# A change to a kernel

A Trainium2 kernel in Tile. Each change is traced through the code before it is run; then its result is given, and at the end why.

## The inputs

From the reference program:

~~~python
D_MODEL = 1024
BATCH = 1
SEQ = 1024
DEPTH = 1
GRID_W = 64
CTX_LEN = 256
N_HEADS = 8
QK_NOPE_DIM = 64
QK_ROPE_DIM = 32
V_HEAD_DIM = 64
QK_DIM = QK_NOPE_DIM + QK_ROPE_DIM
Q_LORA_RANK = 384
KV_LORA_RANK = 256
ROPE_BASE = 10000.0
Q_BLOCK = 128
LRU_WIDTH = 1280
LRU_BLOCKS = 10
LRU_BLOCK_W = LRU_WIDTH // LRU_BLOCKS
LRU_CONV_W = 4
LRU_C = 8.0
FFN_DIM = 2816
FFN_CONV_W = 3
EPS = 1e-6
OFF_KV = Q_LORA_RANK
OFF_KR = OFF_KV + KV_LORA_RANK
OFF_XB = OFF_KR + QK_ROPE_DIM
OFF_YB = OFF_XB + LRU_WIDTH
OFF_G = OFF_YB + LRU_WIDTH
IN_DIM = OFF_G + 2 * D_MODEL
kernel_name = "hybrid_mla_rglru_convffn_dit_block"
~~~

The reference program's inputs, by name, type and shape:

~~~text
x: float32 [1, 1024, 1024]
c: float32 [1, 1024]
ctx: float32 [1, 256, 1024]
c_ctx: float32 [1024]
w_mod: float32 [1, 1024, 6144]
b_mod: float32 [1, 6144]
norm1_g: float32 [1, 1024]
w_in: float32 [1, 1024, 5280]
b_gate: float32 [1, 2048]
q_norm_g: float32 [1, 384]
kv_norm_g: float32 [1, 256]
w_uq: float32 [1, 384, 768]
w_ukv: float32 [1, 256, 1024]
w_o_attn: float32 [1, 512, 1024]
lru_conv_w: float32 [1, 4, 1280]
lru_conv_b: float32 [1, 1280]
lru_w_a: float32 [1, 2, 10, 128, 128]
lru_b_a: float32 [1, 2, 1280]
lru_w_x: float32 [1, 2, 10, 128, 128]
lru_b_x: float32 [1, 2, 1280]
lru_lambda: float32 [1, 2, 1280]
w_o_lru: float32 [1, 1280, 1024]
w_out: float32 [1, 1024, 1024]
norm2_g: float32 [1, 1024]
w_up: float32 [1, 1024, 5632]
ffn_conv_w: float32 [1, 3, 2816]
ffn_conv_b: float32 [1, 2816]
w_down: float32 [1, 2816, 1024]
final_g: float32 [1024]
~~~

## The kernel

This version passes the check below. Parts that the changes do not touch are left out, as marked.

~~~python
from contextlib import ExitStack
import numpy as np
import concourse.bass as bass
import concourse.tile as tile
from concourse import bass_isa, mybir
from concourse.masks import make_identity
F32 = mybir.dt.float32
F32R = mybir.dt.float32r
AF = mybir.ActivationFunctionType
OP = mybir.AluOpType
PSUM = bass.MemoryType.PSUM
RED = bass_isa.ReduceOp
P = 128
D = 1024
T = 1024
C = 256
A = T + C
KT = D // P
H = 8
QK = 96
NOPE = 64
VD = 64
QL = 384
KVL = 256
W = 1280
NB = W // P
F = 2816
NF = F // P
GW = 64
EPS = 1e-6
SCALE = QK ** -0.5
SEGS = ((0, 512), (512, 512), (1024, 256))
M_KV, M_Q, M_XB, M_YB, M_GL = 0, 2, 5, 15, 25
_VECS = [
# ... lines 35 to 38 left out
_VOFF = {}
# ... lines 40 to 43 left out
NV = _n
class Block:
    def __init__(self, tc, a, out, dump=None, stop=99):
        self.tc, self.nc, self.a, self.out = tc, tc.nc, a, out
        self.dump = dump
        self.stop = stop
        self.uid = 0
    def name(self, s):
        self.uid += 1
        return f"{s}_{self.uid}"
    def split(self, src, hi, lo):
        self.nc.scalar.activation(hi, src, AF.Copy)
        self.nc.vector.tensor_tensor(lo, src, hi.bitcast(F32), op=OP.subtract)
    def fetch(self, src, n=D):
        raw = self.wp.tile([P, D], F32, tag="wraw", bufs=3, name=self.name("wraw"))
        self.nc.sync.dma_start(raw[:, :n], src)
        return raw
    def ahead(self, by=3000):
        return self.tc.high_priority(by)
    def load_w(self, src, n=D, raw=None):
        with self.ahead():
            return self._load_w(src, n, raw)
    def _load_w(self, src, n, raw):
        raw = self.fetch(src, n) if raw is None else raw
        hi = self.wp.tile([P, D], F32R, tag="whi", bufs=self.spare, name=self.name("whi"))
        lo = self.wp.tile([P, D], F32R, tag="wlo", bufs=self.spare, name=self.name("wlo"))
        self.split(raw[:, :n], hi[:, :n], lo[:, :n])
        return hi, lo
    def product(self, outs, wts, nk):
        nc = self.nc
        for k in range(nk):
            for j, (wp, rp) in enumerate(((0, 0), (0, 1), (1, 0))):
                for ps, rhs in outs:
                    nc.tensor.matmul(ps, wts(k, wp), rhs(k, rp),
                                     start=(k == 0 and j == 0), stop=(k == nk - 1 and j == 2))
    def vec(self, key, j=0):
        o, _ = _VOFF[key]
        return self.vecs[:, o + j:o + j + 1]
    def run(self):
        tc, nc, a = self.tc, self.nc, self.a
        dt = lambda s, n: tc.dram_tile(s, F32, name=n)
        self.qn_d = [dt([P, 2, T], f"qnd{j}") for j in range(4)]
        self.qr_d = [dt([P, 2, T], f"qrd{j}") for j in range(2)]
        self.k_d = [dt([P, 2, A], f"kd{j}") for j in range(4)]
        self.kr_d = dt([32, 2, A], "krd")
        self.v_d = [dt([P, 2, H, P], f"vd{b}") for b in range(A // P // 2)]
        self.lru_d = [dt([P, 2, T], f"lrud{n}") for n in range(NB)]
        self.gl_d = [dt([P, T], f"gld{n}") for n in range(16)]
        self.yb_d = [dt([P, T], f"ybd{n}") for n in range(KT)]
        self.x2_d = [dt([P, D], f"x2d{n}") for n in range(T // P)]
        self.sum_d = [dt([1, T], f"sumd{h}") for h in range(H - 1)]
        self.inv_d = [dt([1, T], f"invd{h}") for h in range(H - 1)]
        self.mod_d = [dt([1, D], f"modd{n}") for n in range(4)]
        self.ao_d = [dt([P, T], f"aod{n}") for n in range(4)]
        with ExitStack() as ctx:
            pool = lambda n, **k: tc.tile_pool(name=n, bufs=1, reuse_waits="tile", **k)
# ... lines 100 to 103 left out
            self.vecs = cp.tile([P, NV], F32, name="vecs")
            nc.sync.dma_start(self.vecs, a["vecs"])
            self.ident = cp.tile([P, P], F32, name="ident")
            make_identity(nc, self.ident)
            self.ones = cp.tile([P, 1], F32, name="ones")
            nc.vector.memset(self.ones, 1.0)
            self.eps = cp.tile([P, 1], F32, name="eps")
            nc.vector.memset(self.eps, EPS)
            with pool("h", side="right") as hp:
                self.big = lambda n, dt=F32R: hp.tile([P, T], dt, tag="big", bufs=2 * NB, name=n)
# ... lines 114 to 142 left out
    def hrhs(self, g):
        return lambda k, p: self.h[p][k][g]
    def start(self):
# ... lines 146 to 148 left out
        mod = cp.tile([P, 2, KT, 2], F32, name="mod1")
        amp = cp.tile([P, KT, 2], F32, name="amp1")
        cs = cp.tile([P, KT, 2], F32, name="cs")
# ... lines 152 to 155 left out
        with self.pool("st", side="right") as sp:
            wms, xs = [], []
            def mod_load(k):
                wms.append(sp.tile([P, KT, 2 * P], F32, tag="wm", bufs=4, name=f"wm{k}"))
                nc.sync.dma_start(wms[k], a["wmod1"][k])
            def row_load(t):
                xs.append(sp.tile([P, D], F32, tag="x", bufs=A // P, name=f"x{t}"))
                nc.sync.dma_start(xs[t], a["x"][t * P:(t + 1) * P, :] if t < T // P else a["ctx"][t * P - T:(t + 1) * P - T, :])
            def mod_chunk(k):
                zt = pp.tile([P, 3 * 512], F32, tag="z", bufs=2, name=f"modps{k}")
                ps, pt = zt[:2, :2 * P], zt[:, 512:516].rearrange("p (a b) -> p a b", a=2)
                for q in range(KT):
                    nc.tensor.matmul(ps, cs[:, q, :], wms[k][:, q, :], start=(q == 0), stop=(q == KT - 1))
                row = sp.tile([2, 2 * P], F32, tag="modrow", bufs=2, name=f"modrow{k}")
                nc.vector.tensor_copy(row, ps)
                for s in range(2):
                    nc.tensor.transpose(pt[:, s, :], row[:, s * P:(s + 1) * P], self.ident[:2, :2])
                nc.vector.tensor_scalar(mod[:, 0, k, :], pt[:, 0, :], self.vec("bsh1", k), None, op0=OP.add)
                nc.vector.tensor_scalar(mod[:, 1, k, :], pt[:, 1, :], self.vec("bsc1", k), 1.0, op0=OP.add, op1=OP.add)
                nc.vector.tensor_scalar(amp[:, k, :], mod[:, 1, k, :], self.vec("n1", k), None, op0=OP.mult)
            def rows(t):
                r = self.rowscale(sp, xs[t], self.stage("junk"))
                nc.vector.tensor_scalar(xs[t], xs[t], r, None, op0=OP.mult)
            def cols(g, k):
                c0, n = SEGS[g]
                j = 0 if g < 2 else 1
                ps = self.fp.tile([P, 512], F32, tag="f", bufs=2, name=f"tp{g}_{k}")
                for t in range(n // P):
                    nc.tensor.transpose(ps[:, t * P:(t + 1) * P], xs[c0 // P + t][:, k * P:(k + 1) * P], self.ident)
                self.modsplit(ps[:, :n], amp[:, k, j:j + 1], mod[:, 0, k, j:j + 1],
                              self.h[0][k][g], self.h[1][k][g], n)
# ... lines 187 to 200 left out
    def rowscale(self, pool, xt, junk):
        nc = self.nc
        ss = pool.tile([P, 1], F32, tag="ss", bufs=4, name=self.name("ss"))
        nc.scalar.activation(junk, xt, AF.Square, accum_out=ss)
        sd = pool.tile([P, 1], F32, tag="sd", bufs=4, name=self.name("sd"))
        nc.scalar.activation(sd, ss, AF.Sqrt, bias=self.eps, scale=1.0 / D)
        r = pool.tile([P, 1], F32, tag="rs", bufs=4, name=self.name("rs"))
        nc.vector.reciprocal(r, sd)
        return r
    def modsplit(self, ps, amp, sh, hi, lo, n):
        nc = self.nc
        tmp = self.stage("mtmp")
        nc.scalar.activation(tmp[:, :n], ps, AF.Identity, bias=sh, scale=amp)
        nc.vector.tensor_copy(hi, tmp[:, :n])
        nc.vector.tensor_tensor(lo, tmp[:, :n], hi.bitcast(F32), op=OP.subtract)
    def zproj(self, pp, m, nseg, raw=None):
        hi, lo = self.load_w(self.a["wz"][m], raw=raw)
        w = lambda k, p: (hi if p == 0 else lo)[:, k * P:(k + 1) * P]
        ps = pp.tile([P, 3 * 512], F32, tag="z", bufs=2, name=self.name("z"))
        outs = [(ps[:, c0:c0 + n], self.hrhs(g)) for g, (c0, n) in enumerate(SEGS[:nseg])]
        self.product(outs, w, KT)
        return ps
    def latent(self, sp, tag, j, nt, m, n, g_key, raw=None):
        nc = self.nc
        ps = self.zproj(self.pp, m + j, 3 if n == A else 2, raw)[:, :n]
        hi = sp.tile([P, n], F32R, tag=tag + "hi", bufs=nt, name=self.name(tag + "hi"))
        lo = sp.tile([P, n], F32R, tag=tag + "lo", bufs=nt, name=self.name(tag + "lo"))
        g = self.vec(g_key, j)
        nc.scalar.activation(hi, ps, AF.Copy, scale=g)
        nc.vector.scalar_tensor_tensor(lo, ps, g, hi.bitcast(F32), op0=OP.mult, op1=OP.subtract)
        s = sp.tile([P, A], F32, tag="sq", bufs=2, name=self.name("sq"))[:, :n]
        nc.scalar.activation(s, ps, AF.Square)
        return (hi, lo), s
    def norms(self, sp, sq, n, width):
        nc = self.nc
        m = n // P
        ps = self.fp.tile([P, 512], F32, tag="f", bufs=2, name=self.name("sums"))
        for j in range(m):
            nc.tensor.matmul(ps[:, j:j + 1], sq[:, j * P:(j + 1) * P], self.ones, start=True, stop=True)
        r = sp.tile([P, m], F32, name=self.name("r"))
        nc.scalar.activation(r, ps[:, :m], AF.Sqrt, bias=self.eps, scale=1.0 / width)
        nc.vector.reciprocal(r, r)
        ps = self.pp.tile([P, 3 * 512], F32, tag="z", bufs=2, name=self.name("norms"))
        for j in range(m):
            nc.tensor.matmul(ps[:, j * P:(j + 1) * P], r[:, j:j + 1].to_broadcast([P, P]), self.ident,
                             start=True, stop=True)
        rows = sp.tile([P, A], F32, tag="rb", bufs=1, name=self.name("rb"))[:, :n]
        nc.scalar.activation(rows, ps[:, :n], AF.Copy)
        return r, rows
    def latents(self):
        nc, a, pp = self.nc, self.a, self.pp
        half = A // 2
        with self.pool("lat") as sp:
            rings = ["stg"]
            def slot(i=[0]):
                i[0] += 1
                tag = rings[i[0] // 2 % len(rings)]
                return sp.tile([P, 2, half], F32R, tag=tag, bufs=2, name=self.name(tag))
            def store(src, dest, n, rows=P, by=None):
                for c0 in range(0, n, n // 2):
                    cut = slice(c0, c0 + n // 2)
                    x = src[:, cut]
                    if by is not None:
                        x = self.stage("nk")[:, :n // 2]
                        nc.vector.tensor_tensor(x, src[:, cut], by[:, cut], op=OP.mult)
                    st = slot()[:rows, :, :n // 2]
                    self.split(x, st[:, 0, :], st[:, 1, :])
                    nc.gpsimd.dma_start(dest[:, :, cut], st.bitcast(F32))
            kn, ks = zip(*[self.latent(sp, "k", j, 2, M_KV, A, "kvg", self.early[j]) for j in range(2)])
            nc.vector.tensor_tensor(ks[0], ks[0], ks[1], op=OP.add)
            cos = sp.tile([P, T], F32, name="cos")
            sin = sp.tile([P, T], F32, name="sin")
            nc.sync.dma_start(cos, a["cos"])
            nc.sync.dma_start(sin, a["sin"])
            rw = self.wp.tile([P, KT, 32], F32, tag="wraw", bufs=3, name="krraw")
            nc.sync.dma_start(rw, a["wkr"])
            rhl = self.wp.tile([P, KT, 96], F32R, tag="whi", bufs=self.spare, name="krw")
            nc.vector.memset(rhl[:, :, 64:96].bitcast(F32), 0.0)
            self.split(rw, rhl[:, :, 0:32], rhl[:, :, 32:64])
            ps = pp.tile([P, 3 * 512], F32, tag="z", bufs=2, name="krps")
            for k in range(KT):
                for p in range(2):
                    for g, (c0, n) in enumerate(SEGS):
                        nc.tensor.matmul(ps[:96, c0:c0 + n], rhl[:, k, :], self.hrhs(g)(k, p),
                                         start=(k == 0 and p == 0), stop=(k == KT - 1 and p == 1))
            kr = sp.tile([P, A], F32, tag="sq", bufs=2, name="kr")[:32]
            nc.scalar.activation(kr, ps[32:64, :A], AF.Copy)
            nc.vector.tensor_tensor(kr, kr, ps[0:32, :A], op=OP.add)
            self.rope(kr[:, :T], 32, cos, sin, self.stage("rot"))
            store(kr, self.kr_d, A, 32)
            kr_, kb = self.norms(sp, ks[0], A, KVL)
            uk = self.load_w(a["wuk"])
            qn, qs = [], None
            for j in range(4):
                if j < 3:
                    t, s = self.latent(sp, "q", j, 3, M_Q, T, "qg")
                    qn.append(t)
                    if qs is None:
                        qs = s
# ... lines 300 to 302 left out
                ps = pp.tile([P, 3 * 512], F32, tag="z", bufs=2, name=self.name("z"))
                outs = [(ps[:, c0:c0 + n], lambda k, p, c0=c0, n=n: kn[k][p][:, c0:c0 + n]) for c0, n in SEGS]
                self.product(outs, w, 2)
                store(ps[:, :A], self.k_d[j], A, by=kb)
            uv = self.load_w(a["wuv"])
            for b in range(A // P // 2):
                zp = pp.tile([P, 3 * 512], F32, tag="z", bufs=2, name=self.name("vps"))
                for t in range(2):
# ... lines 311 to 313 left out
                    self.product([(ps, lambda k, p: uv[p][:, k * 512:(k + 1) * 512])], sel, 2)
                    st = slot().rearrange("p a b -> p (a b)")[:, :H * P]
                    vt = st.rearrange("p (a e c) -> p a e c", a=4, e=2)
                    pv = ps.rearrange("p (a e c) -> p a e c", a=4, e=2)
                    r = kr_[:, i:i + 1]
                    for e in range(2):
                        hi = vt[:, :, e, 64 * e:64 * e + 64]
                        lo = vt[:, :, e, 64 - 64 * e:128 - 64 * e]
                        nc.scalar.activation(hi, pv[:, :, e, :], AF.Copy, scale=r)
                        nc.vector.scalar_tensor_tensor(lo, pv[:, :, e, :], r, hi.bitcast(F32), op0=OP.mult, op1=OP.subtract)
                    nc.gpsimd.dma_start(self.v_d[b][:, t], st.rearrange("p (a c) -> p a c", a=H).bitcast(F32))
                if b == 0:
                    _, qb = self.norms(sp, qs, T, QL)
                    rings.append("sq")
                if b % 2 == 0:
                    self.fill(b // 2 + 1)
            for i, j in enumerate((4, 0, 1, 5, 2, 3)):
# ... lines 331 to 333 left out
                ps = pp.tile([P, 3 * 512], F32, tag="z", bufs=2, name=self.name("z"))
                outs = [(ps[:, c0:c0 + n], lambda k, p, c0=c0, n=n: qn[k][p][:, c0:c0 + n]) for c0, n in SEGS[:2]]
                self.product(outs, w, 3)
                if j < 4:
                    store(ps[:, :T], self.qn_d[j], T, by=qb)
                else:
                    z = self.stage("zr")
                    nc.vector.tensor_tensor(z, ps[:, :T], qb, op=OP.mult)
                    self.rope(z, P, cos, sin, self.stage("rot"))
                    store(z, self.qr_d[j - 4], T)
    def rope(self, z, n, cos, sin, sw):
        nc = self.nc
        nc.vector.stream_shuffle(sw[:n], z, [(i + 16) % 32 for i in range(32)])
        nc.vector.tensor_tensor(sw[:n], sw[:n], sin[:n], op=OP.mult)
        nc.vector.tensor_tensor(z, z, cos[:n], op=OP.mult)
        nc.vector.tensor_tensor(z, z, sw[:n], op=OP.add)
    def lru(self):
# ... lines 351 to 355 left out
        e = cp.tile([P, n2], F32, name="sp_e")
        z = cp.tile([P, n2], F32, name="sp_z")
        z2 = cp.tile([P, n2], F32, name="sp_z2")
        sp4 = cp.tile([P, n2], F32, name="sp4")
        sp8 = cp.tile([P, n2], F32, name="sp8")
# ... lines 361 to 376 left out
        with self.pool("lru") as sp:
            late = self.late_mod(sp)
            T5 = lambda tag, n, dt=F32, bufs=1: sp.tile([P, A], dt, tag=tag, bufs=bufs, name=self.name(n))
            for b in range(NB):
                ps = self.zproj(pp, M_XB + b, 3)
                xc = T5("xc", "xc")
                cw = lambda k: self.vec("cw", 4 * b + k)
                for c0, n in ((0, T), (T, C)):
                    s, d = ps[:, c0:c0 + n], xc[:, c0:c0 + n]
                    nc.scalar.activation(d, s, AF.Identity, bias=self.vec("cb", b), scale=cw(2))
                    nc.vector.scalar_tensor_tensor(d[:, 2:], s[:, :n - 2], cw(0), d[:, 2:], op0=OP.mult, op1=OP.add)
# ... lines 388 to 392 left out
                gy = sp.tile([P, T], F32, tag="gy", bufs=1, name=self.name("gy"))
                nc.scalar.activation(gy, ps[:, :T], AF.Gelu_apprx_tanh)
                graw = sp.tile([P, 4, P], F32, tag="graw", bufs=1, name=self.name("graw"))
                nc.sync.dma_start(graw, a["wg"][b])
                ghi = sp.tile([P, 4, P], F32R, tag="ghi", bufs=1, name=self.name("ghi"))
                glo = sp.tile([P, 4, P], F32R, tag="glo", bufs=1, name=self.name("glo"))
                self.split(graw, ghi, glo)
                st = []
                for d in range(2):
                    res = []
                    for x in range(2):
                        pg = pp.tile([P, 3 * 512], F32, tag="z", bufs=2, name=self.name("g"))
                        outs = [(pg[:, c0:c0 + n], lambda k, p, c0=c0, n=n: (xh if p == 0 else xl)[:, c0:c0 + n])
                                for c0, n in SEGS]
                        self.product(outs, lambda k, p: (ghi if p == 0 else glo)[:, 2 * d + x, :], 1)
                        t = T5(("ta", "tb")[x], "gate", bufs=2)
                        nc.scalar.activation(t, pg[:, :A], AF.Sigmoid, bias=self.vec(("ba", "bx")[x], 2 * b + d))
                        res.append(t)
                    nc.vector.tensor_tensor(res[1], res[1], xc, op=OP.mult)
                    st.append(res)
                    next(late, None)
                for d in range(2):
                    r = st[d][0]
                    s = T5("tc", "s", bufs=2)
                    i = 2 * b + d
# ... lines 418 to 420 left out
                    nc.vector.tensor_scalar(r, s, -1.0, 1.0, op0=OP.mult, op1=OP.add)
                    nc.vector.scalar_tensor_tensor(s, s, 2.0, s, op0=OP.subtract, op1=OP.mult)
                    st[d].append(s)
                for d in range(2):
                    av, u, s = st[d]
                    nc.scalar.activation(s, s, AF.Sqrt, scale=-1.0)
                    nc.vector.tensor_tensor(u, u, s, op=OP.mult)
# ... lines 428 to 433 left out
                    next(late, None)
                hf, hb = st[0][2], st[1][2]
                nc.vector.tensor_tensor(hf[:, :T], hf[:, :T], hb[:, :T], op=OP.add)
                nc.vector.tensor_tensor(gy, gy, hf[:, :T], op=OP.mult)
                so = sp.tile([P, 2, T], F32R, tag="lo", bufs=1, name=self.name("lruo"))
                self.split(gy, so[:, 0, :], so[:, 1, :])
                nc.gpsimd.dma_start(self.lru_d[b], so.bitcast(F32))
                self.fill(3 + (b + 1) * 9 // NB if b < NB - 1 else 16)
            for _ in late:
                pass
    def attention(self):
        tc, nc, a = self.tc, self.nc, self.a
        sp, pp = self.ap, self.app
        QC = 256
        NT = A // P
        N = H * (T // QC)
        B5 = range(NT // 2)
        neg = sp.tile([P, P], F32R, name="neg")
        nc.vector.memset(neg.bitcast(F32), -1.0 / 64)
        oacc = pp.tile([P, 2, QC], F32, name="oacc")
        kv = {}
        class Rows:
            pass
        def heads(h):
            kts, vts = [], []
            for b in B5:
                kt = sp.tile([QK, 2, 2 * P], F32R, tag="k", bufs=10, name=f"k{h}_{b}")
                cols = slice(2 * P * b, 2 * P * (b + 1))
                nc.sync.dma_start(kt[:NOPE].bitcast(F32), self.k_d[h // 2][NOPE * (h % 2):NOPE * (h % 2 + 1), :, cols])
                nc.sync.dma_start(kt[NOPE:].bitcast(F32), self.kr_d[:, :, cols])
                kts.append(kt)
            for b in B5:
                vt = sp.tile([P, 2, P], F32R, tag="v", bufs=10, name=f"v{h}_{b}")
                nc.sync.dma_start(vt.bitcast(F32), self.v_d[b][:, :, h, :])
                vts.append(vt)
            kv[h] = kts, vts
        def rows(i):
            r = Rows()
            r.i, r.h, r.c = i, i // (T // QC), i % (T // QC)
            r.e = r.h % 2
            if r.c == 0:
                heads(r.h)
            r.k, r.v = kv[r.h]
            r.q = sp.tile([QK, 2, QC], F32R, tag="q", bufs=3, name=f"q{i}")
            cols = slice(r.c * QC, (r.c + 1) * QC)
            nc.sync.dma_start(r.q[:NOPE].bitcast(F32), self.qn_d[r.h // 2][NOPE * r.e:NOPE * (r.e + 1), :, cols])
            nc.sync.dma_start(r.q[NOPE:].bitcast(F32), self.qr_d[r.h // 4][32 * (r.h % 4):32 * (r.h % 4 + 1), :, cols])
            r.mx = sp.tile([P, 2, QC], F32, tag="mx", bufs=1, name=f"mx{i}")
            r.s, r.p, r.ph, r.pl = [], [], [], []
            return r
        def score(r, b):
            s = pp.tile([P, 2, QC], F32, tag="s", bufs=5, name=f"s{r.i}_{b}")
            for j in range(2):
                for i, (kp, qp) in enumerate(((0, 0), (0, 1), (1, 0))):
                    nc.tensor.matmul(s[:, j, :], r.k[b][:, kp, j * P:(j + 1) * P], r.q[:, qp, :],
                                     start=(j == 0 and i == 0), stop=False, skip_group_check=True)
            r.s.append(s)
        def peak(r, b):
            if b == 0:
                nc.scalar.activation(r.mx, r.s[0], AF.Copy)
            else:
                nc.vector.tensor_tensor(r.mx, r.s[b], r.mx, op=OP.max)
        def peak_all(r):
            r.m = sp.tile([P, QC], F32, tag="m", bufs=2, name=f"m{r.i}")
            nc.vector.tensor_tensor(r.m, r.mx[:, 0, :], r.mx[:, 1, :], op=OP.max)
            nc.gpsimd.partition_all_reduce(r.m, r.m, P, RED.max)
        def peak_parts(r):
            r.mf = sp.tile([P, QC], F32R, tag="mf", bufs=2, name=f"mf{r.i}")
            nc.vector.tensor_copy(r.mf, r.m)
            nc.vector.tensor_tensor(r.mf[64:], r.m[64:], r.mf[64:].bitcast(F32), op=OP.subtract)
        def less_peak(r, b):
            nc.tensor.matmul(r.s[b], neg, r.mf.unsqueeze(1).to_broadcast([P, 2, QC]), start=False, stop=True,
                             skip_group_check=True)
        def weight(r, b):
            p = sp.tile([P, 2, QC], F32, tag="p", bufs=5, name=f"p{r.i}_{b}")
            nc.scalar.activation(p, r.s[b], AF.Exp, scale=SCALE)
            r.p.append(p)
        def upper(r, b):
            t = sp.tile([P, 2, QC], F32R, tag="ph", bufs=5, name=f"ph{r.i}_{b}")
            nc.scalar.activation(t, r.p[b], AF.Copy)
            r.ph.append(t)
        def lower(r, b):
            t = sp.tile([P, 2, QC], F32R, tag="pl", bufs=5, name=f"pl{r.i}_{b}")
            nc.vector.tensor_tensor(t, r.p[b], r.ph[b].bitcast(F32), op=OP.subtract)
            r.pl.append(t)
        def add_a(r):
            r.acc = sp.tile([P, 2, QC], F32, tag="acc", bufs=1, name=f"acc{r.i}")
            nc.vector.tensor_tensor(r.acc, r.p[0], r.p[1], op=OP.add)
        def add_b(r):
            r.acb = sp.tile([P, 2, QC], F32, tag="acb", bufs=1, name=f"acb{r.i}")
            nc.gpsimd.tensor_tensor(r.acb, r.p[2], r.p[3], op=OP.add)
            nc.gpsimd.tensor_tensor(r.acb, r.acb, r.p[4], op=OP.add)
        def add_all(r):
            nc.vector.tensor_tensor(r.acc, r.acc, r.acb, op=OP.add)
            r.sm = sp.tile([P, QC], F32, tag="sm", bufs=2, name=f"sm{r.i}")
            nc.vector.tensor_tensor(r.sm, r.acc[:, 0, :], r.acc[:, 1, :], op=OP.add)
            nc.gpsimd.partition_all_reduce(r.sm, r.sm, P, RED.add)
            if r.h < H - 1:
                nc.sync.dma_start(self.sum_d[r.h][:, r.c * QC:(r.c + 1) * QC], r.sm[0:1])
        def value(r, b):
            r.o = oacc[:, r.i % 2, :]
            for j in range(2):
                for i, pt in enumerate((r.ph, r.pl)):
                    nc.tensor.matmul(r.o, r.v[b][:, j, :], pt[b][:, j, :],
                                     start=(b == 0 and j == 0 and i == 0), stop=(b == NT // 2 - 1 and j == 1 and i == 1),
                                     skip_group_check=True)
        def out_a(r):
            r.own, oth = slice(64 * r.e, 64 * r.e + 64), slice(64 - 64 * r.e, 128 - 64 * r.e)
            r.ao = sp.tile([P, QC], F32, tag="ao", bufs=2, name=f"ao{r.i}")
            nc.scalar.activation(r.ao[r.own], r.o[oth], AF.Copy)
        def out_b(r):
            o = r.ao[r.own]
            nc.vector.tensor_tensor(o, r.o[r.own], o, op=OP.add)
            if r.h < H - 1:
                nc.sync.dma_start(self.ao_d[r.h // 2][r.own, r.c * QC:(r.c + 1) * QC], o)
        def divide(r):
            cols = slice(r.c * QC, (r.c + 1) * QC)
            o = r.ao[r.own]
            nc.vector.reciprocal(r.sm[r.own], r.sm[r.own])
            if r.i < N - 1:
                nc.vector.tensor_tensor(o, o, r.sm[r.own], op=OP.mult)
                nc.gpsimd.dma_start(self.ao_d[r.h // 2][r.own, cols], o)
            else:
                nc.vector.tensor_tensor(raw[r.h // 2][r.own, cols], o, r.sm[r.own], op=OP.mult)
        def invert(r):
            if r.h < H - 1 and r.c == T // QC - 1:
                spread = lambda d: d.rearrange("o (p q) -> (o p) q", p=P)
                rs = sp.tile([P, T // P], F32, tag="rs", bufs=2, name=f"rs{r.h}")
                nc.sync.dma_start(rs, spread(self.sum_d[r.h]))
                nc.vector.reciprocal(rs, rs)
                nc.sync.dma_start(spread(self.inv_d[r.h]), rs)
        raw, inv = [], []
        def outputs_load():
            for j in range(4):
                raw.append(self.big(f"raw{j}", F32))
                inv.append(self.big(f"inv{j}", F32))
            for j in range(4):
                if j < 3:
                    nc.sync.dma_start(raw[j], self.ao_d[j])
                else:
                    nc.sync.dma_start(raw[j][:VD], self.ao_d[j][:VD])
                for e in range(2 if j < 3 else 1):
                    nc.sync.dma_start(inv[j][VD * e:VD * (e + 1)], self.inv_d[2 * j + e].to_broadcast([VD, T]))
            self.at = [(self.big(f"ah{j}"), self.big(f"al{j}")) for j in range(4)]
        def outputs(j):
            n = P if j < 3 else VD
            nc.vector.tensor_tensor(raw[j][:n], raw[j][:n], inv[j][:n], op=OP.mult)
        FIRST, LAST = 1, N - 0.5
        upto = lambda x: min(max(0, int(KT * 60 * (x - FIRST) / (LAST - FIRST))), KT * 60)
        lt, raws, parts, hold = self.lt, {}, {}, {}
        def project_f(m, j):
            if m < KT:
                raws[m, j] = self.fetch(a["wol"][m][:, 5 * P * j:5 * P * (j + 1)], 5 * P)
        def project_w(m, j):
            parts[m, j] = self._load_w(None, 5 * P, raws.pop((m, j)))
            project_f(m + 1, j)
        def project(u):
            m, v, q = u // 60, u // 15 % 4, u % 15
            j, g = v // 2, (v in (1, 2)) ^ (m % 2)
            if u % 60 == 0:
                hold["gb"] = self.stage("gb")
                nc.sync.dma_start(hold["gb"], self.gl_d[KT + m])
                hold["st"] = self.stage("yb")
            if j == 0 and q == 0:
                hold[g] = self.fp.tile([P, 512], F32, tag="f", bufs=2, name=f"f{u}")
            f = hold[g]
            hi, lo = parts[m, j]
            k, (wp, rp) = q // 3, ((0, 0), (0, 1), (1, 0))[q % 3]
            nc.tensor.matmul(f, (hi, lo)[wp][:, k * P:(k + 1) * P], lt[5 * j + k][rp][:, g * 512:(g + 1) * 512],
                             start=(j == 0 and q == 0), stop=(j == 1 and q == 14))
            if q < 14:
                return
            if j == 1:
                cut = slice(g * 512, (g + 1) * 512)
                d, gb = hold["st"][:, cut], hold["gb"][:, cut]
                after.append(lambda: nc.scalar.activation(d, f, AF.Copy))
                after.append(lambda: nc.gpsimd.tensor_tensor(d, d, gb, op=OP.mult))
            if v == 3:
                st = hold["st"]
                after.append(lambda: nc.gpsimd.dma_start(self.yb_d[m], st))
            if v % 2 == 1 and m + 1 < KT:
                after.append(lambda: project_w(m + 1, j))
        after = []
        share = lambda x, y: [project(u) for u in range(upto(x), upto(y))]
        with tc.manual_schedule(engines={mybir.EngineType.PE, mybir.EngineType.Activation, mybir.EngineType.DVE,
                                         mybir.EngineType.Pool}):
            cur = rows(0)
            def recurrence(lo, hi):
                for n in range(lo, hi):
                    for p in range(2):
                        t = self.lt[n][p] = self.big(f"l{n}_{p}")
                        tc.keep_in_program_order(nc.sync.dma_start(t.bitcast(F32), self.lru_d[n][:, p, :]))
            recurrence(0, 2)
            for b in B5:
                score(cur, b)
                peak(cur, b)
            project_f(0, 0)
            project_f(0, 1)
            project_w(0, 0)
            peak_all(cur)
            project_w(0, 1)
            peak_parts(cur)
            old = None
            waiting = []
            for i in range(N):
                new = rows(i + 1) if i + 1 < N else None
                if i < 3:
                    recurrence((2, 5, 8)[i], (5, 8, NB)[i])
                for b in B5:
                    less_peak(cur, b)
                if old is not None:
                    add_all(old)
                    out_b(old)
                    waiting.append(old)
                for b in (0, 1, 2):
                    weight(cur, b)
                if new is not None:
                    score(new, 0)
                    peak(new, 0)
                for b in (3, 4):
                    weight(cur, b)
                if new is not None:
                    for b in B5[1:]:
                        score(new, b)
                        peak(new, b)
                add_b(cur)
                if new is not None:
                    peak_all(new)
                for b in B5:
                    upper(cur, b)
                    lower(cur, b)
                while after:
                    after.pop(0)()
                share(i, i + 1)
                for b in B5:
                    value(cur, b)
                if new is not None:
                    peak_parts(new)
                if i == N - 1:
                    outputs(2)
                    outputs(3)
                add_a(cur)
                out_a(cur)
                if old is not None and old.h == H - 1:
                    divide(old)
                if len(waiting) > 1:
                    invert(waiting.pop(0))
                old, cur = cur, new
                if i == N - 3:
                    outputs_load()
                if i == N - 2:
                    outputs(0)
                    outputs(1)
            while after:
                after.pop(0)()
            add_all(old)
            nc.gpsimd.dma_start(raw[3][VD:, :T - QC], self.ao_d[3][VD:, :T - QC])
            out_b(old)
            for j in range(3):
                self.split(raw[j], *self.at[j])
            divide(old)
            self.split(raw[3], *self.at[3])
    def stage(self, n):
        return self.wp.tile([P, T], F32, tag="st", bufs=2, name=self.name(n))
    def fill(self, upto):
        nc = self.nc
        for m in range(self.gl_next, upto):
            hi, lo = self.load_w(self.a["wz"][M_GL + m])
            st = self.stage("gst")
            for g in range(2):
                ps = self.fp.tile([P, 512], F32, tag="f", bufs=2, name=self.name("f"))
                self.product([(ps, self.hrhs(g))], lambda k, p: (hi if p == 0 else lo)[:, k * P:(k + 1) * P], KT)
                nc.scalar.activation(st[:, g * 512:(g + 1) * 512], ps, AF.Sigmoid,
                                     bias=self.vec("bga" if m < 8 else "bgb", m % 8))
            nc.gpsimd.dma_start(self.gl_d[m], st)
        self.gl_next = max(upto, self.gl_next)
    def late_mod(self, sp):
        nc, a, tc = self.nc, self.a, self.tc
        for v in range(4):
            acc = sp.tile([P, D], F32, tag="macc", bufs=2, name=f"macc{v}")
            for k in range(KT):
                w = sp.tile([P, D], F32, tag="mw", bufs=2, name=f"mw{v}_{k}")
                nc.gpsimd.dma_start(w, a["wmod2"][v, k])
                if k == 0:
                    i = nc.vector.tensor_scalar(acc, w, self.cs[:, 0, 0:1], None, op0=OP.mult)
# ... lines 719 to 721 left out
                yield
            nc.gpsimd.partition_all_reduce(acc, acc, P, RED.add)
            bm = sp.tile([P, D], F32, tag="mw", bufs=2, name=f"bm{v}")[:1]
            nc.gpsimd.dma_start(bm, a["rows"][v:v + 1])
            nc.gpsimd.tensor_tensor(acc[:1], acc[:1], bm, op=OP.add)
            nc.gpsimd.dma_start(self.mod_d[v], acc[:1])
    def merge(self):
        tc, nc, a = self.tc, self.nc, self.a
        pp = self.dpp
        m2 = lambda dt, n: self.mp.tile([P, KT, 512], dt, tag="m2", bufs=4, name=n)
        self.g1r, self.g2r = (self.mp.tile([P, D], F32, name=f"g{v}r") for v in range(2))
        with self.pool("mrg", side="right") as sp:
            ld = lambda n: sp.tile([P, D], F32, tag="ld", bufs=4, name=n)
            at = self.at
            first = self.fetch(a["woa"][0], 4 * P)
            self.stage("place")
            nc.gpsimd.dma_start(self.g1r, self.mod_d[0].to_broadcast([P, D]))
            nc.gpsimd.dma_start(self.g2r, self.mod_d[3].to_broadcast([P, D]))
            self.late = self.mp.tile([P, 2 * KT], F32, name="mod2")
            for v in (1, 2):
                nc.gpsimd.dma_start(self.late[:, (v - 1) * KT:v * KT], self.mod_d[v].rearrange("o (k p) -> p (o k)", p=P))
            mg = [m2(F32, f"mg{g}") for g in range(2)]
            for m in range(KT):
                hi, lo = self.load_w(a["woa"][m], 4 * P, None if m else first)
                ps = pp.tile([P, T], F32, tag="z", bufs=3, name=f"ya{m}")
                outs = [(ps[:, c0:c0 + n], lambda k, p, c0=c0, n=n: at[k][p][:, c0:c0 + n]) for c0, n in SEGS[:2]]
                self.product(outs, lambda k, p: (hi if p == 0 else lo)[:, k * P:(k + 1) * P], 4)
                ga, yb = ld(f"ga{m}"), ld(f"yb{m}")
                nc.sync.dma_start(ga, self.gl_d[m])
                nc.sync.dma_start(yb, self.yb_d[m])
                nc.vector.tensor_tensor(ga, ga, ps, op=OP.mult)
                for g in range(2):
                    c = slice(g * 512, (g + 1) * 512)
                    nc.vector.tensor_tensor(mg[g][:, m, :], ga[:, c], yb[:, c], op=OP.add)
            wt = []
            for k in range(KT):
                raw = self.fetch(a["wout"][k])
                ts = (self.big(f"woh{k}"), self.big(f"wol{k}"))
                self.split(raw, *ts)
                wt.append(ts)
            o = _VOFF["n2"][0]
            amp = self.cp.tile([P, KT], F32, name="amp2")
            nc.vector.scalar_tensor_tensor(amp, self.late[:, KT:], 1.0, self.vecs[:, o:o + KT], op0=OP.add, op1=OP.mult)
            self.h2 = []
            for g in range(2):
                xs = []
                for t4 in range(4):
                    t = 4 * g + t4
                    ms = [self.wp.tile([P, KT, P], F32R, tag=("whi", "wlo")[p], bufs=self.spare, name=f"ms{p}_{t}") for p in range(2)]
# ... lines 771 to 774 left out
                    ps = pp.tile([P, D], F32, tag="z", bufs=3, name=f"yo{t}")
# ... lines 776 to 785 left out
                for k in range(KT):
                    ps = self.fp.tile([P, 512], F32, tag="f", bufs=2, name=f"tq{g}_{k}")
# ... lines 788 to 791 left out
    def ffn(self):
# ... lines 793 to 795 left out
        with self.pool("ffn", side="right") as sp:
            x2 = []
            for t in range(nt):
                xt = sp.tile([P, D], F32, name=f"x2_{t}")
# ... lines 800 to 804 left out
            def up(j, apart=False):
                hi, lo = self.load_w(a["wup"][j])
                ps = pp.tile([P, T], F32, tag="z", bufs=3, name=self.name("up"))
                outs = [(ps[:, c0:c0 + n], r) for c0, n, r in rhs]
                for o in [[x] for x in outs] if apart else [outs]:
                    self.product(o, lambda k, p: (hi if p == 0 else lo)[:, k * P:(k + 1) * P], KT)
                return ps
            G = 2
            for f0 in range(0, NF, G):
                acts, wds = [], []
                for f in range(f0, f0 + G):
# ... lines 816 to 824 left out
                    act = sp.tile([P, 2, T], F32R, tag="act", bufs=4, name=f"act{f}")
# ... lines 826 to 829 left out
                    wd = sp.tile([P, 2, D], F32R, tag="wd", bufs=4, name=f"wd{f}")
                    self.split(raw, wd[:, 0, :], wd[:, 1, :])
                    wds.append(wd)
                for t in range(nt):
                    for c0 in (0, 512):
                        ps = self.fp.tile([P, 512], F32, tag="f", bufs=2, name=self.name("dn"))
# ... lines 836 to 844 left out
def layout(i):
    f = np.ascontiguousarray
    def tiles(w):
        k, m = w.shape
        return f(w.reshape(k // P, P, m // P, P).transpose(2, 1, 0, 3))
    def col(v):
        return v.reshape(-1, P).T
# ... lines 852 to 878 left out
    def perdir(v):
        return v.reshape(2, NB, P).transpose(2, 1, 0).reshape(P, 2 * NB)
# ... lines 881 to 892 left out
    cid = np.tile(np.arange(GW), T // GW).astype(np.float32)
# ... lines 894 to 896 left out
    a["cos"] = f(np.tile(np.concatenate([cos, cos]), (4, 1)).astype(np.float32))
    a["sin"] = f(np.tile(np.concatenate([-sin, sin]), (4, 1)).astype(np.float32))
    return a
def kernel(**inputs):
    import concourse.bacc as bacc
    from concourse.bass_utils import run_bass_kernel_spmd
    arrays = layout({k: np.asarray(v) for k, v in inputs.items()})
    nc = bacc.Bacc("TRN2", target_bir_lowering=False, num_devices=1)
    aps = {k: nc.dram_tensor(f"in_{k}_dram", v.shape, F32, kind="ExternalInput").ap() for k, v in arrays.items()}
    out = nc.dram_tensor("out_0_dram", (T, D), F32, kind="ExternalOutput").ap()
    with tile.TileContext(nc) as tc:
        Block(tc, aps, out).run()
    r = run_bass_kernel_spmd(nc, [{f"in_{k}_dram": v for k, v in arrays.items()}], core_ids=[0])
    return r.results[0]["out_0_dram"].reshape(1, T, D)
~~~

## The check

Each version is built for the chip and then run in the instruction-level simulator with its race detector on. The run must end, and the outputs must be finite and agree with the reference within bounds. A version can fail by a data race, a semaphore race, a deadlock, NaN or inf, wrong values, a read of memory that it has not written, or a refusal by the build. The simulator fills memory that was never written with NaN and refuses most reads of bytes that still belong to an earlier tile. Tile gives a tile its slot at its first write; tiles of one tag take their slots in the order in which the code first writes them, while other ready work may be reordered; a deadlock over slots is found when the kernel is built. The race detector takes semaphore waits and drains, with what follows from them, as order. Queue order serves between TensorE's matmuls and transposes, except in the row-tile case below; on another engine it does not order a compute instruction's write after an earlier compute instruction's read, whatever the distance. It also counts as data races, when nothing orders them, two engines on one PSUM bank and 32-partition quadrant, reads included; two matmuls from different row tiles of one tiling mode into one bank and quadrant; and two Pool instructions in which different Q7 cores both read or both write the same 16 partitions, the cores being counted from each operand's start partition. A wait on an engine's compute instruction covers its earlier compute instructions. Most reads of SBUF or PSUM bytes last written under another tensor's name are refused, padding included.

## Change 1, to the kernel above

~~~diff
--- before.py
+++ after.py
@@ -85,7 +85,7 @@
         self.qn_d = [dt([P, 2, T], f"qnd{j}") for j in range(4)]
         self.qr_d = [dt([P, 2, T], f"qrd{j}") for j in range(2)]
         self.k_d = [dt([P, 2, A], f"kd{j}") for j in range(4)]
-        self.kr_d = dt([32, 2, A], "krd")
+        self.kr_d = dt([33, 2, A], "krd")
         self.v_d = [dt([P, 2, H, P], f"vd{b}") for b in range(A // P // 2)]
         self.lru_d = [dt([P, 2, T], f"lrud{n}") for n in range(NB)]
         self.gl_d = [dt([P, T], f"gld{n}") for n in range(16)]
@@ -287,7 +287,11 @@
             nc.scalar.activation(kr, ps[32:64, :A], AF.Copy)
             nc.vector.tensor_tensor(kr, kr, ps[0:32, :A], op=OP.add)
             self.rope(kr[:, :T], 32, cos, sin, self.stage("rot"))
-            store(kr, self.kr_d, A, 32)
+            store(kr, self.kr_d[:32], A, 32)
+            st = slot()[:1]
+            nc.vector.memset(st.bitcast(F32), -1.0)
+            for c0 in (0, half):
+                nc.gpsimd.dma_start(self.kr_d[32:, :, c0:c0 + half], st.bitcast(F32))
             kr_, kb = self.norms(sp, ks[0], A, KVL)
             uk = self.load_w(a["wuk"])
             qn, qs = [], None
@@ -448,8 +452,6 @@
         NT = A // P
         N = H * (T // QC)
         B5 = range(NT // 2)
-        neg = sp.tile([P, P], F32R, name="neg")
-        nc.vector.memset(neg.bitcast(F32), -1.0 / 64)
         oacc = pp.tile([P, 2, QC], F32, name="oacc")
         kv = {}
         class Rows:
@@ -457,7 +459,7 @@
         def heads(h):
             kts, vts = [], []
             for b in B5:
-                kt = sp.tile([QK, 2, 2 * P], F32R, tag="k", bufs=10, name=f"k{h}_{b}")
+                kt = sp.tile([QK + 1, 2, 2 * P], F32R, tag="k", bufs=10, name=f"k{h}_{b}")
                 cols = slice(2 * P * b, 2 * P * (b + 1))
                 nc.sync.dma_start(kt[:NOPE].bitcast(F32), self.k_d[h // 2][NOPE * (h % 2):NOPE * (h % 2 + 1), :, cols])
                 nc.sync.dma_start(kt[NOPE:].bitcast(F32), self.kr_d[:, :, cols])
@@ -471,22 +473,22 @@
             r = Rows()
             r.i, r.h, r.c = i, i // (T // QC), i % (T // QC)
             r.e = r.h % 2
-            if r.c == 0:
-                heads(r.h)
+            if i == 0 or r.c == 2 and r.h < H - 1:
+                heads(r.h + (i > 0))
             r.k, r.v = kv[r.h]
-            r.q = sp.tile([QK, 2, QC], F32R, tag="q", bufs=3, name=f"q{i}")
+            r.q = sp.tile([QK + 1, 2, QC], F32R, tag="q", bufs=3, name=f"q{i}")
             cols = slice(r.c * QC, (r.c + 1) * QC)
             nc.sync.dma_start(r.q[:NOPE].bitcast(F32), self.qn_d[r.h // 2][NOPE * r.e:NOPE * (r.e + 1), :, cols])
-            nc.sync.dma_start(r.q[NOPE:].bitcast(F32), self.qr_d[r.h // 4][32 * (r.h % 4):32 * (r.h % 4 + 1), :, cols])
+            nc.sync.dma_start(r.q[NOPE:QK].bitcast(F32), self.qr_d[r.h // 4][32 * (r.h % 4):32 * (r.h % 4 + 1), :, cols])
             r.mx = sp.tile([P, 2, QC], F32, tag="mx", bufs=1, name=f"mx{i}")
             r.s, r.p, r.ph, r.pl = [], [], [], []
             return r
         def score(r, b):
             s = pp.tile([P, 2, QC], F32, tag="s", bufs=5, name=f"s{r.i}_{b}")
             for j in range(2):
-                for i, (kp, qp) in enumerate(((0, 0), (0, 1), (1, 0))):
-                    nc.tensor.matmul(s[:, j, :], r.k[b][:, kp, j * P:(j + 1) * P], r.q[:, qp, :],
-                                     start=(j == 0 and i == 0), stop=False, skip_group_check=True)
+                for qp in range(2):
+                    nc.tensor.matmul(s[:, j, :], r.k[b][:QK, 0, j * P:(j + 1) * P], r.q[:QK, qp, :],
+                                     start=(j == 0 and qp == 0), stop=False, skip_group_check=True)
             r.s.append(s)
         def peak(r, b):
             if b == 0:
@@ -497,13 +499,12 @@
             r.m = sp.tile([P, QC], F32, tag="m", bufs=2, name=f"m{r.i}")
             nc.vector.tensor_tensor(r.m, r.mx[:, 0, :], r.mx[:, 1, :], op=OP.max)
             nc.gpsimd.partition_all_reduce(r.m, r.m, P, RED.max)
-        def peak_parts(r):
-            r.mf = sp.tile([P, QC], F32R, tag="mf", bufs=2, name=f"mf{r.i}")
-            nc.vector.tensor_copy(r.mf, r.m)
-            nc.vector.tensor_tensor(r.mf[64:], r.m[64:], r.mf[64:].bitcast(F32), op=OP.subtract)
+        def peak_row(r):
+            nc.vector.tensor_copy(r.q[QK:, 0, :], r.m[QK:QK + 1])
         def less_peak(r, b):
-            nc.tensor.matmul(r.s[b], neg, r.mf.unsqueeze(1).to_broadcast([P, 2, QC]), start=False, stop=True,
-                             skip_group_check=True)
+            for j in range(2):
+                nc.tensor.matmul(r.s[b][:, j, :], r.k[b][:, 1, j * P:(j + 1) * P], r.q[:, 0, :],
+                                 start=False, stop=(j == 1), skip_group_check=True)
         def weight(r, b):
             p = sp.tile([P, 2, QC], F32, tag="p", bufs=5, name=f"p{r.i}_{b}")
             nc.scalar.activation(p, r.s[b], AF.Exp, scale=SCALE)
@@ -590,10 +591,6 @@
         def project(u):
             m, v, q = u // 60, u // 15 % 4, u % 15
             j, g = v // 2, (v in (1, 2)) ^ (m % 2)
-            if u % 60 == 0:
-                hold["gb"] = self.stage("gb")
-                nc.sync.dma_start(hold["gb"], self.gl_d[KT + m])
-                hold["st"] = self.stage("yb")
             if j == 0 and q == 0:
                 hold[g] = self.fp.tile([P, 512], F32, tag="f", bufs=2, name=f"f{u}")
             f = hold[g]
@@ -605,15 +602,22 @@
                 return
             if j == 1:
                 cut = slice(g * 512, (g + 1) * 512)
-                d, gb = hold["st"][:, cut], hold["gb"][:, cut]
-                after.append(lambda: nc.scalar.activation(d, f, AF.Copy))
-                after.append(lambda: nc.gpsimd.tensor_tensor(d, d, gb, op=OP.mult))
-            if v == 3:
-                st = hold["st"]
-                after.append(lambda: nc.gpsimd.dma_start(self.yb_d[m], st))
+                def evacuate():
+                    if v == 2:
+                        hold["gb"], hold["st"] = self.stage("gb"), self.stage("yb")
+                        nc.sync.dma_start(hold["gb"], self.gl_d[KT + m])
+                    gb, st = hold["gb"], hold["st"]
+                    nc.scalar.activation(st[:, cut], f, AF.Copy)
+                    after.append(lambda: nc.gpsimd.tensor_tensor(st[:, cut], st[:, cut], gb[:, cut], op=OP.mult))
+                    if v == 3:
+                        after.append(lambda: nc.gpsimd.dma_start(self.yb_d[m], st))
+                clear.append(evacuate)
             if v % 2 == 1 and m + 1 < KT:
                 after.append(lambda: project_w(m + 1, j))
-        after = []
+        clear, after = [], []
+        def settle(l):
+            while l:
+                l.pop(0)()
         share = lambda x, y: [project(u) for u in range(upto(x), upto(y))]
         with tc.manual_schedule(engines={mybir.EngineType.PE, mybir.EngineType.Activation, mybir.EngineType.DVE,
                                          mybir.EngineType.Pool}):
@@ -632,7 +636,7 @@
             project_w(0, 0)
             peak_all(cur)
             project_w(0, 1)
-            peak_parts(cur)
+            peak_row(cur)
             old = None
             waiting = []
             for i in range(N):
@@ -656,19 +660,19 @@
                     for b in B5[1:]:
                         score(new, b)
                         peak(new, b)
+                settle(clear)
                 add_b(cur)
                 if new is not None:
                     peak_all(new)
                 for b in B5:
                     upper(cur, b)
                     lower(cur, b)
-                while after:
-                    after.pop(0)()
                 share(i, i + 1)
                 for b in B5:
                     value(cur, b)
                 if new is not None:
-                    peak_parts(new)
+                    peak_row(new)
+                settle(after)
                 if i == N - 1:
                     outputs(2)
                     outputs(3)
@@ -684,8 +688,8 @@
                 if i == N - 2:
                     outputs(0)
                     outputs(1)
-            while after:
-                after.pop(0)()
+            settle(clear)
+            settle(after)
             add_all(old)
             nc.gpsimd.dma_start(raw[3][VD:, :T - QC], self.ao_d[3][VD:, :T - QC])
             out_b(old)
~~~

### Trace

1. The hunks, in order.
- `kr_d` grows to `[33, 2, A]` in DRAM.
- `latents`: `store` writes `kr_d[:32]`; one more `slot()` tile (tag `stg`, bufs 2) is memset to -1 on one partition and sent to row 32 by two Pool DMAs.
- `neg` and its memset go.
- Tag `k` tiles become `[97, 2, 256]`.
- `heads` for the next head moves to `r.c == 2` (tags `k`, `v`, bufs 10); tag `q` tiles become 97 rows, and the DMAs fill rows 0 to 95.
- `score` keeps two of three products, on rows `:QK` (PSUM tag `s`).
- `peak_parts` (tag `mf`) becomes `peak_row`, a DVE copy into `r.q[96:, 0, :]`; `less_peak` becomes two 97-row matmuls.
- `project`: the two `st` tiles and the evacuation move into `evacuate`, queued in `clear`; `settle` is new.
- Main loop: `settle(clear)` stands before `add_b`, `settle(after)` after `value`, and both in the tail.

2. Is row 32 of `kr_d` fully written? `st` is `[1, 2, 640]`, and `c0` = 0 and 640 cover columns 0 to 1279 of both parts. The memset covers every byte that the DMAs read. The tag is `stg`, since `rings` gains `sq` only later. The extra call shifts the `i[0] // 2` parity, which only changes which tag a later tile takes. Each such tile is written, sent out and released, and its 5120 bytes equal the `sq` size, A × 4. In `heads`, `kt[NOPE:]` is rows 64 to 96, 33 rows, matching `kr_d[:, :, cols]`.

3. Who writes row 96 of `r.q`? Part 0 comes from `peak_row`; part 1 is never written. `score` reads `r.q[:QK, qp, :]` only, and `less_peak` reads `r.q[:, 0, :]` only, so the unwritten half-row is never touched. `peak_row(cur)` precedes the loop, and `peak_row(new)` in trip i precedes `less_peak` in trip i+1. `r.m[96:97]` is valid after `partition_all_reduce`. Input and output both start at partition 96, one quadrant, with one SBUF input. The 97-row operands start at partition 0, so no second row tile appears. With bufs 3, q(i+1) takes the slot of q(i-2), last read in trip i-2.

4. Is the arithmetic kept? The sum is khi·qhi + khi·qlo + klo·qhi + (-1)·m, the same three products. The maximum now comes from a partial score rounded to F32R. It is one constant per query column, shared by all ten key tiles, and it cancels in the division by `sm`. The missing klo term is small, so `Exp` cannot overflow.

5. Do the written-bits accumulate? A tile `s` is 2 × 256 fp32, one bank. `start` is set only at j=0, qp=0. The Trainium skill, "PSUM — Partial Sum Buffer", states that this clears the bits of the whole bank, and that a later matmul overwrites where a bit is clear and adds where it is set. So j=1, qp=0 overwrites, qp=1 adds, and both `less_peak` matmuls add. Tile orders them after the `peak` reads of that bank.

6. Does the early `heads` close a cycle over slots? `rows(4h+2)` is written in trip 4h+1 and loads head h+1 into the slots of head h-1. The keys of h-1 are now last read by `less_peak` in trip 4h-1, and its values by `value` in trip 4h-1. Both are earlier in program order. `rows(2)` loads head 1, `rows(26)` loads head 7, and h=7 is excluded. Every `kv[r.h]` exists before use.

7. Timing of `project`. `upto(x)` = int(480(x-1)/30.5): upto(2)=15, 3→31, 4→47, 5→62, 6→78, 9→125, 31→472, 32→480. Trip i covers upto(i) to upto(i+1). For m=0, g runs 0, 1, 1, 0 over v. Tile f0 starts at u=0 and f15 at u=15. At u=44 (trip 3) evacuate A of f15 is queued, and it runs in trip 4 before `share`. At u=59 (trip 4) evacuate B of f0 is queued. At u=60, also trip 4, `f60` is allocated and needs the slot of f15, already evacuated earlier in that trip. B runs in trip 5 before u=75 needs the second slot. For m=1, v=2 ends at u=104 (trip 7), is evacuated in trip 8, and u=120 lies later in trip 8. A trip spans at most 16 units, so 60m+44 and 60m+60 share a trip only if both fit a 16-unit range; they need 17. For the second slot, 60m+59 and 60m+75 are likewise 17 units. Each allocation therefore finds its slot evacuated earlier in program order.

8. Weights: `project_w(m+1, 0)` is queued at u=60m+29 and needed at 60m+60; `project_w(m+1, 1)` is queued at 60m+59 and needed at 60m+75. `settle(after)` now runs in the same trip, after `share`, so both exist in time, earlier than before. `parts[m, j]` was last read at the queuing unit. `self.spare` is set in left-out lines.

9. Closures. `evacuate` is defined per call of `project`, so `v`, `m`, `f`, `cut` are that call's own. `hold["gb"]` and `hold["st"]` are read at evacuation; B(m) runs long before A(m+1) replaces them. `st` gets both halves: v=2 and v=3 have opposite g. The multiply is queued before the store, and the store before the next pair of `st` tiles. With bufs 2, `gb` and `yb` of m+1 wait on the Pool multiply and the DMA of m, both written earlier. The `gb` DMA on the SP queue now waits less than in the old position. Other users of `stage` during attention do not appear in the printed lines; `run` is partly left out.

10. The last trips. u=464 (m=7, v=2) falls in trip 30, range 456 to 471, so A runs in trip 31. u=479 falls in trip 31; B runs in the tail `settle(clear)`, and `settle(after)` emits the multiply and the `yb_d[7]` store that `merge` reads. Nothing stays queued.

11. Neighbours. The ACT copy reads a bank of `f` while the PE writes the other `f` tile or an `s` tile, which are distinct banks. The Pool multiply now stands between `peak_all` and the next `partition_all_reduce` on `sm`, on different tiles; its in-place operands start at partition 0, and its halves are disjoint columns. The removed `neg` and `mf` carried only waits for `less_peak`, which now waits on `peak_row` through `r.q`. SBUF use per partition shrinks.

12. No fault follows from the printed lines. The riskiest new access is the read of `r.q` row 96 in `less_peak`, closed by `peak_row` and by the index `[:, 0, :]`. The residual risks are a build rule on 97-row F32R operands or on the single-partition write, where the Trainium skill does not say, and slot counts in left-out lines. The version is expected to pass.

Verdict before the run: it passes the check (chance of passing: 77 in 100).

### Result

The version passed the check.

## Why change 1 passed

A near version read memory that it had not written, or went out of bounds:

~~~text
RuntimeError: Attempt to read data for sbuf tensor yb_557_5352 (id: 629) accessed memory that's potentially conflicting with
  - gst_545_4957 (line 701, 
~~~

From that version to this one:

~~~diff
--- before.py
+++ after.py
@@ -592,8 +592,4 @@
             m, v, q = u // 60, u // 15 % 4, u % 15
             j, g = v // 2, (v in (1, 2)) ^ (m % 2)
-            if u % 60 == 0:
-                hold["gb"] = self.stage("gb")
-                nc.sync.dma_start(hold["gb"], self.gl_d[KT + m])
-                hold["st"] = self.stage("yb")
             if j == 0 and q == 0:
                 hold[g] = self.fp.tile([P, 512], F32, tag="f", bufs=2, name=f"f{u}")
@@ -607,10 +603,14 @@
             if j == 1:
                 cut = slice(g * 512, (g + 1) * 512)
-                d, gb = hold["st"][:, cut], hold["gb"][:, cut]
-                clear.append(lambda: nc.scalar.activation(d, f, AF.Copy))
-                after.append(lambda: nc.gpsimd.tensor_tensor(d, d, gb, op=OP.mult))
-            if v == 3:
-                st = hold["st"]
-                after.append(lambda: nc.gpsimd.dma_start(self.yb_d[m], st))
+                def evacuate():
+                    if v == 2:
+                        hold["gb"], hold["st"] = self.stage("gb"), self.stage("yb")
+                        nc.sync.dma_start(hold["gb"], self.gl_d[KT + m])
+                    gb, st = hold["gb"], hold["st"]
+                    nc.scalar.activation(st[:, cut], f, AF.Copy)
+                    after.append(lambda: nc.gpsimd.tensor_tensor(st[:, cut], st[:, cut], gb[:, cut], op=OP.mult))
+                    if v == 3:
+                        after.append(lambda: nc.gpsimd.dma_start(self.yb_d[m], st))
+                clear.append(evacuate)
             if v % 2 == 1 and m + 1 < KT:
                 after.append(lambda: project_w(m + 1, j))
~~~

The weak place is the order of the queued work on `hold["st"]` for v = 2 and v = 3. In the near version each `project` call queued the ACT copy in `clear` and the Pool multiply in `after` together. `settle(after)` follows `share(i, i + 1)` in the same trip, but `settle(clear)` comes only in the next trip, so the multiply was written before the copy that fills its half. For m = 0, u = 44 falls in trip 3 (units 31 to 46): the multiply read `yb` in trip 3, and the copy came in trip 4.

The slot of tag `st` still held an earlier `gst` tile from `fill`, the pair that the message names: `yb_557_5352` against `gst_545_4957`. The message does not name the reading instruction; by the printed code the multiply is the first instruction written on a `yb` tile, so it is the first to read one. The rule is the check's: most reads of bytes last written under another tensor's name are refused.

In the passing version `evacuate` issues `nc.scalar.activation(st[:, cut], f, AF.Copy)` first and only then appends the multiply and, for v = 3, the `yb_d[m]` store. On a chip the near order would likely leave the first half ungated and send out the second before its copy (not run).

The trace in hindsight. The forecast was right, and steps 7, 9 and 10 decided it by placing each evacuation before the work queued behind it. Step 9 did not name copy-before-multiply as the order that matters; step 12 ranked row 96 of `r.q` as riskiest instead. Step 6 holds: head h-1's last trip is 4h-1, before `rows(4h+2)` in trip 4h+1. Step 8 is false in saying that `project_w(m+1, 1)` is "needed at 60m+75": `j = v // 2` becomes 1 only at v = 2, so the first use is at 60m+90. The error left less room than the code has and did not change the verdict. Steps 8 and 9 rested on left-out lines (`self.spare`, other `stage` users). The pass settles that the build accepts the 97-row operands and the single-partition write; it settles nothing about the chip.

To carry over. When deferred work on one tile is split over two queues that are drained at different points of a loop, find the trip in which each entry is emitted and check that the tile's first write comes before its first read.
